# A change to a kernel

A Trainium2 kernel in raw Bass. Each change is traced through the code before it is run; then its result is given, and at the end why.

## The inputs

From the reference program:

~~~python
D_MODEL = 1024
BATCH = 1
SEQ = 512
DEPTH = 1
MIX_WIDTH = D_MODEL
CONV_WIDTH = MIX_WIDTH // 2
CONV_GROUPS = 8
CONV_K = 3
MLSTM_HEADS = 4
MLSTM_V_DIM = (MIX_WIDTH - CONV_WIDTH) // MLSTM_HEADS
MLSTM_QK_DIM = MLSTM_V_DIM // 2
CHUNK = 128
D_FF = 2816
FFN_RESIDUAL_SCALE = 0.5
EPS = 1e-6
NEG_INF = -1e30
IN_SIZES = (CONV_WIDTH, CONV_WIDTH, CONV_WIDTH,
            MLSTM_HEADS * MLSTM_QK_DIM, MLSTM_HEADS * MLSTM_QK_DIM,
            MLSTM_HEADS * MLSTM_V_DIM, MLSTM_HEADS * MLSTM_V_DIM,
            2 * MLSTM_HEADS, 2 * MLSTM_HEADS)
W_IN_COLS = sum(IN_SIZES)
N_HEADS = 16
HEAD_DIM = D_MODEL // N_HEADS
D_ATTN = N_HEADS * HEAD_DIM
BLOCK_Q = 128
SB_SCALE = HEAD_DIM ** -0.5
POOL_WINDOWS = (2, 4, 8, 16)
N_POOL_GROUPS = len(POOL_WINDOWS)
D_POOL = D_MODEL
POOL_GROUP_DIM = D_POOL // N_POOL_GROUPS
SPLITS = (D_ATTN, D_ATTN, D_ATTN, D_ATTN, D_POOL, D_POOL, D_MODEL, D_MODEL)
IN_COLS = sum(SPLITS)
_drawn_inputs = setup_inputs
def setup_inputs(seed=0):
    out = dict(first_inputs(seed))
    for name, value in second_inputs(seed + 1).items():
        if name != "x":
            out[name + "_2"] = value
    return out
def setup_inputs(seed=0):
    import zlib
    import numpy as np
    out = dict(_drawn_inputs(seed))
    spreads = {}
    factors = {'conv_b': 4.475,
     'gate_i_bias': 8.0,
     'mlstm_norm': 3.189,
     'norm_ffn2_post': 3.614,
     'norm_gain_2': 8.0,
     'b_ada_2': 8.0,
     'pool_scale_2': 8.0}
    for name, (base, spread) in spreads.items():
        noise = np.random.default_rng([zlib.crc32(name.encode()), seed]).standard_normal(out[name].shape)
        drawn = base * np.exp(spread * noise) if base else spread * noise
        out[name] = __import__('jax').numpy.asarray(drawn.astype(out[name].dtype))
    for name, factor in factors.items():
        out[name] = (out[name] * factor).astype(out[name].dtype)
    return out
~~~

## The kernel

This version passes the check below. Parts that the changes do not touch are left out, as marked.

~~~python
import concourse.bass as bass
from concourse import mybir
from contextlib import ExitStack
fp32 = mybir.dt.float32
f32r = mybir.dt.float32r
bf16 = mybir.dt.bfloat16
ALU = mybir.AluOpType
ACT = mybir.ActivationFunctionType
AX = mybir.AxisListType
P = 128
T = 512
TB = T // P
D = 1024
KD = D // P
FF = 2816
KF = FF // P
SLOT = 2048
# ... lines 18 to 25 stand in the diff
DV = 128
CONV = 512
QO, KO, VO, OO, GO = 3 * CONV, 3 * CONV + 256, 3 * CONV + 512, 3 * CONV + 1024, 3 * CONV + 1536
PAIRS = 8
WINDOWS = (2, 4, 8, 16)
ZSCALE = 0.125
NFO = KF // 2
PLAIN = (2, 2)
SEVEN = tuple(NFO - n for n in PLAIN)
PLAIN_AT, SEVEN_AT = (0, PLAIN[0]), (0, SEVEN[0])
PRODS = 7
S_F1I = 0
S_F1O = S_F1I + 2 * PLAIN[0]
S_MIX = S_F1O + NFO
S_MO = S_MIX + 12
# ... lines 41 to 48 left out
MIXER = [(0, "qk", {6: [("spread",)], 7: [("rows", 0)]}),
         (0, "v", {}),
         (0, "cg", {0: [("rows", 2)], 4: [("S", 0, 0, 0), ("S", 0, 0, 1)], 5: [("S", 0, 0, 2), ("S", 0, 0, 3), ("cols",)], 6: [("prep", 0, 0, 0)],
                    7: [("vt", 0, 0), ("vt", 0, 1), ("prep", 0, 0, 1), ("weigh", 0, 0, 0)]}),
         (0, "o", {0: [("weigh", 0, 0, 1)], 2: [("mm", 0, 0, 0), ("div", 0, 0, 0)], 3: [("S", 0, 1, 0)],
                   4: [("mm", 0, 0, 1), ("S", 0, 1, 1), ("div", 0, 0, 1)], 5: [("S", 0, 1, 2), ("prep", 0, 1, 0)], 6: [("S", 0, 1, 3)],
                   7: [("prep", 0, 1, 1), ("weigh", 0, 1, 0)]}),
         (1, "qk", {0: [("weigh", 0, 1, 1)], 2: [("mm", 0, 1, 0), ("div", 0, 1, 0)], 3: [("prep", 1, 0, 0)], 4: [("mm", 0, 1, 1), ("div", 0, 1, 1)],
                    5: [("hn", 0, 0)], 6: [("hn", 0, 1)]}),
         (1, "v", {0: [("hx", 0, 0), ("hx", 0, 1)], 6: [("S", 1, 0, 0), ("S", 1, 0, 1)],
                   7: [("S", 1, 0, 2), ("hy", 0, 0)]}),
         (0, "hc", {0: [("S", 1, 0, 3), ("hy", 0, 1), ("prep", 1, 0, 1), ("weigh", 1, 0, 0), ("weigh", 1, 0, 1)], 1: [("hz", 0, 0), ("hz", 0, 1)], 2: [("vt", 1, 0), ("vt", 1, 1)],
                    4: [("mm", 1, 0, 0), ("S", 1, 1, 0), ("div", 1, 0, 0)], 5: [("S", 1, 1, 1), ("prep", 1, 1, 0)], 6: [("mm", 1, 0, 1), ("S", 1, 1, 2), ("div", 1, 0, 1)],
                    7: [("S", 1, 1, 3)]}),
         (0, "bg", {0: [("prep", 1, 1, 1), ("weigh", 1, 1, 0)], 1: [("weigh", 1, 1, 1)], 4: [("mm", 1, 1, 0), ("div", 1, 1, 0)],
                    5: [("conv", 0)], 6: [("mm", 1, 1, 1), ("div", 1, 1, 1), ("hn", 1, 0)], 7: [("hn", 1, 1)]}),
         (1, "o", {2: [("hx", 1, 0), ("hx", 1, 1)], 6: [("hy", 1, 0)], 7: [("hy", 1, 1)]}),
# ... lines 66 to 72 stand in the diff
        for step in during[k]:
            if step[0] in ("S", "cols", "vt", "hy"):
                WORK[step] = len(WORK) + 1
MIX_OUT = (0, 2, 3, 1)
PRODUCTS = ("B11", "T1", "T2", "B22", "T3", "B21", "T4")
T_SUMS = {"T1": 1, "T2": 2, "T3": 3, "T4": 4}
S_READY = {"T1": 1, "B22": 2, "T3": 3, "T2": 4}
OPENS = ("B11", "T1", "B21")
RING = (0, 1, 2, 3, 0, 1, 2)
ADA = 3 * D // 4
BANK1, BANK2, BANK5 = (0, 1), 4, 5
MIX_READ = {entry[:2]: n + 1 for n, entry in enumerate(MIXER)}
ATT_PE = {0: [("Q", 0, 0), ("Q", 0, 1), ("PV", 1), ("V",)], 1: [("Q", 0, 2)], 2: [("Q", 0, 3)], 4: [("T", 0, 0), ("Q", 1, 0)],
          5: [("T", 0, 1)], 7: [("Q", 1, 1), ("T", 0, 2), ("Q", 1, 2)], 8: [("T", 0, 3)], 9: [("Q", 1, 3)],
# ... lines 87 to 91 left out
ATT_DVE = {0: [("Q", 0, 0), ("sum", 1), ("gate",), ("Q", 0, 1), ("lo", 0, 0), ("V",)], 1: [("Q", 0, 2)],
           4: [("T", 0, 0), ("Q", 0, 3)], 5: [("T", 0, 1), ("lo", 0, 1), ("Q", 1, 0)], 7: [("T", 0, 2), ("zs",), ("Q", 1, 1)],
           8: [("T", 0, 3), ("Q", 1, 2)], 9: [("Q", 1, 3), ("gal",)], 10: [("T", 1, 0), ("lo", 1, 0)],
           12: [("T", 1, 1), ("k low",), ("sum", 0)], 13: [("T", 1, 2), ("q low",)], 15: [("T", 1, 3), ("lo", 1, 1)]}
# ... lines 96 to 98 left out
        self.engine, self.sem, self.base, self.n, self.i, self.per = engine, sem, 0, 0, None, 0
# ... lines 100 to 111 left out
def program(nc, a, out):
    with ExitStack() as ctx:
        keep = ctx
        def sb(name, shape, dt=fp32, where=None):
            return (where or keep).enter_context(nc.sbuf_tensor(name, shape, dt))
# ... lines 117 to 143 left out
        gmod = sb("gmod", [P, KD])
        cT = sb("cT", [P, 2, TB, 64])
        d4 = sb("d4", [P, 2, TB // 2])
        h4 = sb("h4", [P, HEADS, TB])
        invc = sb("invc", [P, 4, 16])
        h7 = sb("h7", [P, T])
        v4 = sb("v4", [P, TB])
        room = sb("room", [P, 24])
        with ExitStack() as phase:
            hid = sb("hid", [P, KF, T], where=phase)
            up1 = sb("up1", [P, 2, T // 2], where=phase)
            gate1 = sb("gate1", [P, 2, T // 2], where=phase)
            gate2 = sb("gate2", [P, 2, T // 2], where=phase)
# ... lines 157 to 162 stand in the diff
            sl = sb("sl", [P, 3, KD // 2, T // 2], f32r, where=phase)
            t4 = sb("t4", [P, KD // 2, CB], where=phase)
            ada = sb("ada", [P, 3 * D], where=phase)
        with ExitStack() as phase:
            xtok = sb("xtok", [P, TB, D], where=phase)
        with ExitStack() as phase:
            outS = sb("outS", [P, TB, D], where=phase)
            fin = sb("fin", [P, KD, T], where=phase)
            fsq = sb("fsq", [P, 8, T], where=phase)
            facc = sb("facc", [P, 2, T], where=phase)
            fold = sb("fold", [P, T], where=phase)
        with ExitStack() as phase:
            with ExitStack() as inner:
                gh = sb("gh", [P, KD, P], f32r, where=inner)
                gl = sb("gl", [P, KD, P], f32r, where=inner)
            with ExitStack() as inner:
                yh = sb("yh", [P, 2, 2, T], f32r, where=inner)
                yl = sb("yl", [P, 2, 2, T], f32r, where=inner)
# ... lines 181 to 192 left out
            with ExitStack() as inner:
                ql = sb("ql", [P, 2, T], f32r, where=inner)
# ... lines 195 to 198 left out
            with ExitStack() as inner:
                k2m = sb("k2m", [P, 2, T], f32r, where=inner)
                q2m = sb("q2m", [P, 2, T], f32r, where=inner)
# ... lines 202 to 210 left out
        with ExitStack() as phase:
            gah = sb("gah", [P, KD, T], f32r, where=phase)
            gal = sb("gal", [P, KD, T], f32r, where=phase)
            with ExitStack() as inner:
                wTh = sb("wTh", [P, TB, T], f32r, where=inner)
                wTl = sb("wTl", [P, TB, T], f32r, where=inner)
                Gc = sb("Gc", [P, P * TB * (TB + 1) // 2 + 64], where=inner)
                Wt = sb("Wt", [P, P * TB * (TB + 1) // 2], where=inner)
                vph = sb("vph", [P, 2, TB, P], f32r, where=inner)
                vp = sb("vp", [P, 2, TB, P], f32r, where=inner)
                zs = sb("zs", [P, T], where=inner)
                ga = sb("ga", [P, T], where=inner)
                be = sb("be", [P, 2, T], where=inner)
                g1 = sb("g1", [P, 2, T], where=inner)
                q2 = sb("q2", [P, 2, T], f32r, where=inner)
                k2 = sb("k2", [P, 2, T], f32r, where=inner)
                kl = sb("kl", [P, 2, T], f32r, where=inner)
            dh = sb("dh", [P, KD, T], f32r, where=phase)
            dl = sb("dl", [P, KD, T], f32r, where=phase)
            with ExitStack() as inner:
                zb = sb("zb", [P, KD, T], where=inner)
                uS = sb("uS", [P, 2, T], where=inner)
                p1 = sb("p1", [P, 2, T], where=inner)
# ... lines 234 to 238 left out
        ps = ctx.enter_context(nc.psum_tensor("ps", [P, 8, T], fp32))
# ... lines 240 to 242 left out
        slot_used = sem("slot_used")
# ... lines 244 to 248 left out
        x_ready = sem("x_ready")
# ... lines 250 to 252 left out
        var_done, rstd_done, rb_done = sem("var_done"), sem("rstd_done"), sem("rb_done")
        bank_done = sem("bank_done")
# ... lines 255 to 264 left out
        ev_done, rs_done = sem("ev_done"), sem("rs_done")
# ... lines 266 to 322 left out
        def whole(o, last, j):
            return (bank_done, BANKS[o] + j + 1) if j < 7 else (slot_used, last + 1)
        def half_whole(o, last, h, j):
            return (bank_done, BANKS[o] + 8 * h + j + 1) if 8 * h + j < 15 else (slot_used, last + 1)
# ... lines 327 to 331 left out
        NORM = {0: 0, 1: 1, 2: 3, 3: 4, 4: 6, 5: 7, 6: 8, 7: 9}
# ... lines 333 to 358 left out
        def gained_pair(o, h, q):
            c = PAIR[q]
            return by_pair(hid[:, 8 + 4 * h + c // 2, :] if o == 0 else E[:, h, c // 2, :])
        BASE_IN = S_F1I, S_F2I
        AHEAD = {S_MIX + 1: 1, S_F2I + 1: 2}
# ... lines 364 to 367 left out
        def x_turned(h, j):
            return ps[:, X_BANK[h][j // 4 * 2 + j % 2], COLS[ORDER[j] > ORDER[j ^ 2]]]
        def x_pair(h, q):
            c = min(ORDER[q // 2 * 4 + q % 2], ORDER[q // 2 * 4 + q % 2 + 2])
# ... lines 372 to 403 left out
        def _(sp):
# ... lines 405 to 472 left out
            for j, (p, kind, _) in enumerate(MIXER):
                n = S_MIX + j
# ... lines 475 to 512 left out
        double = {S_MIX + j for j, s in enumerate(MIXER) if s[1] == "qk"} | set(range(S_ATT, S_POOL + 2))
# ... lines 514 to 517 left out
        def _(pool):
# ... lines 519 to 545 left out
            def add_residual(stage):
                for h in range(2):
                    for q in range(1, 4):
                        c = PAIR[q]
# ... lines 550 to 565 left out
            pool.wait_ge(slot_used, S_MIX + 2)
# ... lines 567 to 580 left out
            pool.wait_ge(slot_used, S_ATT)
# ... lines 582 to 586 left out
            for j in range(1, KD - 1, 2):
                k = ORDER[j]
                pool.wait_ge(t_done, 8 * T_OF[5] + j + 1)
                nc.gpsimd.tensor_tensor(xT[:, k, :], tt[:, j % 2, :], xT[:, k, :], ALU.add).then_inc(x_odd, 1)
            for h in range(2):
                for q in range(1, 4 - h):
# ... lines 593 to 595 left out
                    nc.gpsimd.tensor_tensor(facc[:, h, :], fsq[:, 4 * h, :] if q == 1 else facc[:, h, :], fsq[:, 4 * h + q, :],
                                            ALU.add).then_inc(acc_step, 1)
                if h == 0:
                    pool.wait_ge(acc_step, ACC[7] + 3)
                    nc.gpsimd.tensor_tensor(fold[:, COLS[0]], facc[:, 0, COLS[0]], facc[:, 0, COLS[1]], ALU.add).then_inc(acc_step, 1)
        @block.scalar
        def _(act):
# ... lines 603 to 607 left out
            def hi(n, i=0):
                step = landed[n] - landed[n - 2] if n >= 2 else 16
                act.wait_ge(raw_full[n % 2], i * step + landed[n])
                if n >= 2:
                    act.wait_ge(slot_used, i * 2 + (n - 1))
# ... lines 613 to 616 left out
            def squares(stage, ready, banks=False):
                for j, k in enumerate(ORDER):
# ... lines 619 to 623 left out
                    elif stage:
                        act.wait_ge(*((acc_step, ACC[stage]) if j == 0 else (sum_done, NORM[stage])))
# ... lines 626 to 629 left out
            def root(stage, h=None):
                act.wait_ge(var_done, NORM[stage] + (h or 0) + 1)
# ... lines 632 to 635 left out
            def pre_norm(stage, pre, x_stage, shift=False):
                squares(stage, lambda j, k: act.wait_ge(*((x_ready, XB[x_stage] + j // 2 + 1) if j % 2 == 0 else (x_odd, XO[x_stage] + j // 2 + 1))))
                root(stage)
                for j, k in enumerate(ORDER):
# ... lines 640 to 644 left out
            def turned_hi(h, j):
                k = ORDER[j]
# ... lines 647 to 654 left out
            def carry_over(stage, last, gain, x_stage, pre_gain):
                o, base = HALVED[stage], 8 * HALVED[stage]
                def squared(h, q):
                    c = PAIR[q]
# ... lines 659 to 666 left out
                def read_out(h, q):
                    for c in range(PAIR[q], PAIR[q] + 2):
                        if h == 0 or c < 7:
                            last = nc.scalar.activation(gained_of(o, h, c), ps[:, c, COLS[h]], ACT.Copy, scale=pcol(gain, c))
                    last.then_inc(ev_done, 1)
# ... lines 672 to 674 left out
                def high(h, q):
                    act.wait_ge(*((x_ready, XB[x_stage] + h + 1) if q == 0 else (x_odd, XO[x_stage] + 3 * h + q)))
                    for k in ORDER[2 * q:2 * q + 2]:
                        nc.scalar.activation(ah[:, k, COLS[h]], xT[:, k, COLS[h]], ACT.Copy, scale=pcol(pre_gain, k)).then_inc(ah_done, 1)
                def next_square(h, q):
                    c = PAIR[q]
                    act.wait_ge(sum_done, NORM[stage] + h + 1)
# ... lines 682 to 716 left out
            def ffn(f, stage, base_in, base_out, first):
                def unit(j, i=0):
                    act.wait_ge(hid_ready, i * 2 + (f * NFO + j + 1))
                    if j >= 2:
                        act.wait_ge(slot_used, i * 2 + (base_out + j - 1))
# ... lines 722 to 726 left out
                def plain(i, after=True):
                    initial = isinstance(i, int) and i == 0
                    if after and (f or not initial):
                        hi(base_in + 2, i)
                    if initial:
                        root(stage)
                    if initial and not f:
# ... lines 734 to 738 left out
                    if after and (f or not initial):
# ... lines 740 to 751 left out
                def pair(i, par, begin=False, end=False):
# ... lines 753 to 765 left out
                    if begin:
                        act.wait_ge(slot_used, base_out)
# ... lines 768 to 811 left out
                act.wait_ge(slot_used, base_out - 1)
# ... lines 813 to 831 left out
                if not f:
                    act.wait_ge(ada_step, 8)
                    hi_ahead(S_MIX + 1)
# ... lines 835 to 877 left out
            carry_over(1, S_MIX - 1, "norm_ffn1_post", 1, "norm_mix_pre")
# ... lines 879 to 882 left out
            def mixer_step(kind, *step):
                if kind == "spread":
                    hi(S_MIX + 2)
# ... lines 886 to 928 left out
            for n, (p, what, during) in enumerate(MIXER):
                b = 2 * (n % 2) if n else 6
                for k in range(KD):
                    if k == 3 and n and MIXER[n - 1][1] != "qk":
                        hi(S_MIX + n + 1)
                    for step in during.get(k, ()):
                        mixer_step(*step)
                if what == "qk":
                    if n:
                        hi(S_MIX + n + 2)
# ... lines 939 to 950 left out
            act.wait_ge(slot_used, S_MO)
# ... lines 952 to 967 left out
            def att_step(step, r):
# ... lines 969 to 1005 left out
                elif kind == "v2":
                    act.wait_ge(slot_used, r * 2 + (S_ATT + 2))
                    nc.scalar.activation(v2[:], ps[:, 2, :], ACT.Copy).then_inc(ve_done, 1)
                elif kind == "sz":
                    act.wait_ge(slot_used, r * 2 + (S_ATT + 2))
# ... lines 1011 to 1018 left out
            def hi_half(n, half, i=0):
                at = (OTHER, FIRST)[half]
                if half == 0:
                    act.wait_ge(raw_full[n % 2], i * (landed[n] - landed[n - 2]) + landed[n])
                    act.wait_ge(slot_used, i * 2 + (n - 1))
                nc.scalar.activation(wh[n % 2][:, at], raw[n % 2][:, at], ACT.Copy).then_inc(hi_done if half else hi_front, 1)
            def read_k(i):
                act.wait_ge(slot_used, i * 2 + (S_ATT + 1))
# ... lines 1027 to 1056 left out
            def pool_slot(j):
                kind, g = POOL_ORDER[j]
                b = 2 * (j % 2)
                act.wait_ge(slot_used, S_POOL + j + 1)
# ... lines 1061 to 1096 left out
            def branches(c):
                first, last = (isinstance(c, int) and c == x for x in (0, 3))
                for j in range(4):
                    n = S_FIN + j
                    act.wait_ge(raw_full[n % 2], c * 32 + landed[n + 2])
                    act.wait_ge(slot_used, c * 4 + (n + 1))
# ... lines 1103 to 1122 left out
            def final_square(h, q):
                c = PAIR[q]
                act.wait_ge(x_ready, XB[4] + 8 * h + 2 * q + 2)
                nc.scalar.activation(by_pair(fsq[:, 4 * h + q, :]), xT[:, c:c + 2, COLS[h]], ACT.Square).then_inc(sq_done, 1)
            def last_square(c):
                act.wait_ge(x_ready, XB[4] + 8 + 6 + c + 1)
                nc.scalar.activation(fsq[:, 7, COLS[c]], xT[:, PAIR[3] + c, COLS[1]], ACT.Square).then_inc(sq_done, 1)
# ... lines 1130 to 1134 left out
            for q in range(4):
                final_square(0, q)
                for c in range(2):
                    gained(0, PAIR[q] + c)
            for q in range(2):
                final_square(1, q)
                for c in range(2):
                    gained(1, PAIR[q] + c)
            root(7, 0)
            act.wait_ge(rstd_done, NORM[7] + 1)
# ... lines 1145 to 1147 left out
            for c in range(2):
                gained(1, PAIR[2] + c)
            for c in range(2):
                last_square(c)
                gained(1, PAIR[3] + c)
            root(7, 1)
            act.wait_ge(rstd_done, NORM[7] + 2)
# ... lines 1155 to 1157 left out
        def _(dve):
            chain = Chain(dve, dve_self)
            def lo(n, i=0):
                dve.wait_ge(hi_done, i * 2 + (n + 1))
                nc.vector.tensor_tensor(wl[n % 2][:], raw[n % 2][:], wh[n % 2][:].bitcast(fp32), ALU.subtract).then_inc(lo_done, 2 if n + 1 in AHEAD else 1)
# ... lines 1163 to 1165 left out
            def inverse(stage, bank):
                dve.wait_ge(sum_done, NORM[stage] + 1)
                if stage in (0, 4):
                    chain.link(nc.vector.tensor_scalar(v4[:], ps[:, bank, 0:T:P], 1.0 / D, EPS, ALU.mult, ALU.add))
                    nc.vector.reciprocal(r4[:], v4[:]).then_inc(var_done, 1)
                    chain.link(nc.vector.tensor_scalar(v4[:], v4[:], EPS, None, ALU.mult))
                    return
                if stage == 5:
                    chain.link(nc.vector.scalar_tensor_tensor(r4[:], ps[:, bank, 0:T:P], 1.0 / D, v4[:], ALU.mult, ALU.add))
                else:
                    chain.link(nc.vector.tensor_scalar(r4[:], ps[:, bank, 0:T:P], 1.0 / D, EPS, ALU.mult, ALU.add))
                nc.vector.reciprocal(r4[:], r4[:]).then_inc(var_done, 1)
            def variance(stage, bank, spread=True):
                inverse(stage, bank)
                dve.wait_ge(*((rb_done if spread else rstd_done), NORM[stage] + 1))
            def half_variance(stage, bank, h):
                dve.wait_ge(sum_done, NORM[stage] + h + 1)
                part = r4[:, 2 * h:2 * h + 2]
                if stage == 1:
                    chain.link(nc.vector.scalar_tensor_tensor(part, ps[:, bank, 0:2 * P:P], 1.0 / D, v4[:, 2 * h:2 * h + 2], ALU.mult, ALU.add))
                else:
                    chain.link(nc.vector.tensor_scalar(part, ps[:, bank, 0:2 * P:P], 1.0 / D, EPS, ALU.mult, ALU.add))
                nc.vector.reciprocal(part, part).then_inc(var_done, 1)
            def pre_norm(stage, pre, gain, between, shift=False):
                inverse(stage, 6)
                between()
                dve.wait_ge(rb_done, NORM[stage] + 1)
                def scaled(j):
                    if j >= 2:
                        dve.wait_ge(a_ready, READY[pre] + j - 1)
                    k = ORDER[j]
                    nc.vector.scalar_tensor_tensor(tt[:, j % 2, :], xT[:, k, :], gain(k), ps[:, 6, :], ALU.mult, ALU.mult).then_inc(t_done, 1)
                scaled(0)
                for j, k in enumerate(ORDER):
# ... lines 1200 to 1207 left out
            def turned_lo(h, j):
                k = ORDER[j]
# ... lines 1210 to 1215 left out
            def carry_over(stage, last, gain, x_stage, pre, pre_gain, early):
                o, base = HALVED[stage], 8 * HALVED[stage]
                def squares_added(h, q):
                    dve.wait_ge(sq_done, 8 * stage + 4 * h + q + 1)
                    if h or q == 2:
                        dve.wait_ge(*((sum_done, NORM[stage] + 1) if q == 1 else (acc_step, ACC[stage] + 2 * h + 1)))
                    nc.vector.tensor_tensor(acc[:], sq_of(o, h, 0) if q == 1 else acc[:], sq_of(o, h, q), ALU.add).then_inc(acc_step, 1)
                def normed(h, q):
# ... lines 1224 to 1227 left out
                    dve.wait_ge(ev_done, base + n + 1)
                    dve.wait_ge(*((rb_done, NORM[stage] + h + 1) if q == 0 else (rs_done, 2 * o + h + 1)))
                    spread = ps[:, (7, 5)[h], COLS[0]] if q == 0 else rstd[:, COLS[h]]
                    target = by_pair(tt[:, q % 2, :])
                    if n == 4:
                        nc.vector.tensor_tensor(target[:, 0, :], gained_of(o, 1, 6), spread, ALU.mult)
                        nc.vector.scalar_tensor_tensor(target[:, 1, :], h7[:, COLS[0]], pcol(gain, 7), spread, ALU.mult, ALU.mult).then_inc(t_done, 1)
                    else:
                        nc.vector.tensor_tensor(target, gained_pair(o, h, q), spread.unsqueeze(1).to_broadcast([P, 2, T // 2]),
                                                ALU.mult).then_inc(t_done, 1)
                def added(h):
                    c = PAIR[0]
                    dve.wait_ge(t_done, base + 4 * h + 1)
                    nc.vector.tensor_tensor(xT[:, c:c + 2, COLS[h]], by_pair(tt[:, 0, :]), xT[:, c:c + 2, COLS[h]], ALU.add).then_inc(x_ready, 1)
                def low(h, q):
                    for j in (2 * q, 2 * q + 1):
                        k = ORDER[j]
# ... lines 1245 to 1258 left out
                half_variance(stage, 7, 0)
# ... lines 1260 to 1270 left out
                half_variance(stage, 5, 1)
# ... lines 1272 to 1289 left out
            def add_squares(stage):
                for j in range(1, 7):
                    dve.wait_ge(sq_done, 8 * stage + j + 1)
                    dve.wait_ge(*((sum_done, NORM[stage]) if j == 1 else (acc_step, ACC[stage] + j - 1)))
                    nc.vector.tensor_tensor(acc[:], sq[:, 0, :] if j == 1 else acc[:], sq[:, j % 2, :], ALU.add).then_inc(acc_step, 1)
            def post_norm(stage, o, last, gain, x_stage):
                add_squares(stage)
                variance(stage, 7)
                def scaled(j):
                    if j >= 2:
                        dve.wait_ge(*((x_ready, XB[x_stage] + j // 2) if j % 2 == 0 else (x_odd, XO[x_stage] + j // 2)))
                    k = ORDER[j]
# ... lines 1302 to 1304 left out
                def added(j):
                    k = ORDER[j]
# ... lines 1307 to 1315 left out
                for j in range(5, 8):
                    dve.wait_ge(sq_done, 8 * 6 + j + 1)
                    dve.wait_ge(*((sum_done, NORM[6]) if j == 5 else (acc_step, ACC[6] + j - 5)))
                    nc.vector.tensor_tensor(acc[:], sq6(4) if j == 5 else acc[:], sq6(j), ALU.add).then_inc(acc_step, 1)
            def ffn(f, stage, base_in, base_out, first):
                r2 = rstd[:].unsqueeze(1).to_broadcast([P, 2, T])
                r_half = [rstd[:, COLS[h]].unsqueeze(1).to_broadcast([P, 2, T // 2]) for h in range(2)]
                def unit(j, i=0):
                    dve.wait_ge(rhi_done, i * 2 + ((R_F1, R_F2)[f] + j + 1))
                    nc.vector.tensor_tensor(rl(j), hid[:, bass.ds(i * 4 + 2 * j, 2), :], rh(j).bitcast(fp32), ALU.subtract).then_inc(rlo_done, 1)
                first_pair = SEVEN_AT[f]
                last = first_pair + SEVEN[f] - 1
                def scaled_gate(i):
                    dve.wait_ge(slot_used, i * 2 + (base_in + 1))
                    bank = 6 if isinstance(i, int) and i == 0 else 0
                    nc.vector.tensor_tensor(gt, ps[:, bank:bank + 2, :], r2, ALU.mult).then_inc(gt_done, 1)
                def plain_hidden(i):
                    dve.wait_ge(silu_done, i + (PLAIN_AT[f] + 1))
                    dve.wait_ge(slot_used, i * 2 + (base_in + 2))
# ... lines 1335 to 1343 stand in the diff
                    scaled_gate(i)
                    plain_hidden(i)
                    if f or not initial:
                        lo(base_in + 3, i)
                def low(k, i, n):
                    dve.wait_ge(p_hi, i * 2 * PRODS + (PRODS * n + k + 1))
                    nc.vector.tensor_tensor(ring_of(wl, f, k), weight_of(f, PRODUCTS[k]), ring_of(wh, f, k).bitcast(fp32), ALU.subtract).then_inc(p_lo, 1)
                def weight_sum(name, i, n, before=True):
                    if name == "T3" or before:
                        dve.wait_ge(p_lo, i * 2 * PRODS + (PRODS * n + {"T1": -2, "T2": -4, "T3": 2, "T4": 0}[name]))
                    for block in {"T1": ("B11", "B12"), "T2": ("B22",), "T3": (), "T4": ("B21",)}[name]:
                        dve.wait_ge(raw_block[block], i * 32 + 16 * (n + 1))
                    if name == "T4" or name == "T2":
                        dve.wait_ge(t_sum, i * 8 + (4 * n + (1 if name == "T2" else 2)))
# ... lines 1358 to 1462 left out
                lo(base_out + 1)
                def modulation(i, b):
                    cols = ada[:, bass.ds(i * ADA, ADA)]
# ... lines 1466 to 1479 left out
                with dve.Fori(0, 4) as i:
                    if not f:
                        chain.enter(i, 6)
                    for j in range(2):
                        lo(base_out + j + 2, i)
# ... lines 1485 to 1489 left out
                lo(base_out + 10)
                unit(10)
                first()
                if not f:
                    lo_ahead(S_MIX + 1)
                lo(base_out + 11)
# ... lines 1496 to 1514 left out
            lo(1)
            for q in (2, 3):
                x_copy(1, q)
            for j in range(1, 7):
                if j == 2:
                    lo(2)
# ... lines 1521 to 1532 left out
                for q in range(4):
                    cols = slice(32 * q, 32 * q + HEADS)
                    last = nc.vector.tensor_tensor(gl[:, :, cols], gw[:, :, HEADS * q:HEADS * q + HEADS],
                                                   gh[:, :, cols].bitcast(fp32), ALU.subtract)
                last.then_inc(gw_lo, 1)
            def first_bank():
                dve.wait_ge(*whole(2, S_ATT - 1, 0))
                nc.vector.tensor_copy(h7[:], ps[:, 7, :]).then_inc(h7_done, 1)
            ffn(0, 0, S_F1I, S_F1O, gates_lo)
            carry_over(1, S_MIX - 1, "norm_ffn1_post", 1, 1, "norm_mix_pre", early=False)
            def mixer_step(kind, *step):
                if kind == "ada":
                    dve.wait_ge(ada_mm, 1)
                    chain.link(nc.vector.tensor_tensor(mod[:], ps[:, 0, 0:24], par[:, col["b_ada_2"]:col["b_ada_2"] + 24], ALU.add))
# ... lines 1547 to 1553 stand in the diff
                    dve.wait_ge(gate_mm, 1)
                    nc.vector.tensor_tensor(zrow, ps[:, 4, :], rstd[:], ALU.mult).then_inc(zr_done, 1)
                    dve.wait_ge(z_done, 1)
                    nc.vector.scalar_tensor_tensor(lrow, zrow, -1.0, zrow, ALU.mult, ALU.min).then_inc(abs_done, 1)
                elif kind == "rows" and step[0] == 1:
                    dve.wait_ge(ln_done, 1)
                    chain.link(nc.vector.scalar_tensor_tensor(frow, zrow[64:128, :], 0.0, lrow[64:128, :], ALU.min, ALU.subtract))
                    f, r = slice(0, 32), slice(32, 64)
                    zeros = zero1[0:32, :].to_broadcast([32, T])
                    zeros_r = zero1[32:64, :].to_broadcast([32, T])
                    nc.vector.tensor_tensor_scan(brow[f, :], frow[f, :], zeros, 0.0, ALU.add, ALU.add)
                    chain.link(nc.vector.tensor_tensor_scan(brow[r, ::-1], frow[r, ::-1], zeros_r, 0.0, ALU.add, ALU.add))
                    chain.link(nc.vector.tensor_tensor(crow, zrow[0:64, :], brow, ALU.subtract))
                    nc.vector.tensor_tensor_scan(mrow[f, :], crow[f, :], crow[f, :], NEG, ALU.max, ALU.max)
# ... lines 1568 to 1638 left out
                elif kind == "split":
                    unit = MIX_OUT[step[0]]
                    dve.wait_ge(rhi_done, R_MO + step[0] + 1)
                    nc.vector.tensor_tensor(yl[:, step[0], :, :], y_unit[unit], yh[:, step[0], :, :].bitcast(fp32),
                                            ALU.subtract).then_inc(rlo_done, 1)
            for n, (p, what, during) in enumerate(MIXER):
                b = 2 * (n % 2) if n else 6
                for k in range(KD):
                    if k == 3 and n and MIXER[n - 1][1] != "qk":
                        lo(S_MIX + n + 1)
                    for step in during.get(k, ()):
                        mixer_step(*step)
                dve.wait_ge(slot_used, S_MIX + n + 1)
                sums, r2 = ps[:, b:b + 2, :], rstd[:].unsqueeze(1).to_broadcast([P, 2, T])
# ... lines 1653 to 1664 stand in the diff
                    dve.wait_ge(edges, 1)
                    for h in range(2):
                        own, other = HALF[h], HALF[1 - h]
                        nc.vector.tensor_tensor(k2m[other, h, :], kS[own, :], k2m[own, h, :].bitcast(fp32), ALU.subtract)
                        last = nc.vector.tensor_tensor(ql[own, h, :], qS[own, :], q2m[own, h, :].bitcast(fp32), ALU.subtract)
                    last.then_inc(qk_lo, 1)
                elif what == "v":
                    if p:
                        dve.wait_ge(wk_free, WORK["vt", 0, 1])
                    nc.vector.tensor_tensor(vT[:], sums, r2, ALU.mult).then_inc(pf_done, 1)
                elif what == "o":
                    nc.vector.tensor_tensor(sgo[:, 2 * p:2 * p + 2, :], sums, r2, ALU.mult).then_inc(pf_done, 1)
                elif what == "cg":
                    if p:
                        dve.wait_ge(*evacuated[0, "hc"])
                    nc.vector.tensor_tensor(cgS[:], sums, rsq.unsqueeze(1).to_broadcast([P, 2, T]), ALU.mult).then_inc(pf_done, 1)
                elif what == "hc":
                    dve.wait_ge(*evacuated[p, "cg"])
                    dve.wait_ge(edges, 1)
                    nc.vector.tensor_tensor(ux[:, :, 1:T + 1], cgS[:], sums, ALU.mult).then_inc(pf_done, 1)
                elif what == "bg":
                    nc.vector.tensor_tensor((yA, yB)[p][:, 0:2, :], ct[:], sums, ALU.mult).then_inc(pf_done, 1)
            for j in range(2):
# ... lines 1688 to 1691 left out
                lo(S_MO + j + 1)
            lo(S_MO + 3)
            lo_ahead(S_F2I + 1)
            lo(S_MO + 4)
# ... lines 1696 to 1707 left out
            def att_step(step, r):
# ... lines 1709 to 1751 left out
                elif kind == "lo":
# ... lines 1753 to 1795 left out
            lo(S_ATT + 2)
# ... lines 1797 to 1830 left out
            lo(S_POOL + 3)
# ... lines 1832 to 1836 left out
            for j in range(3, 8):
                lo(S_POOL + j + 1)
# ... lines 1839 to 1843 left out
            for g in range(4):
                if g < 3:
                    dve.wait_ge(pw_mm, g + 1)
                else:
                    dve.wait_ge(slot_used, S_FIN)
# ... lines 1849 to 1856 left out
                if g == 1:
                    lo(S_FIN)
# ... lines 1859 to 1861 left out
            lo(S_FIN + 1)
# ... lines 1863 to 1866 left out
            def branches(c):
                last = isinstance(c, int) and c == 3
                for j in range(4):
                    n = S_FIN + j
                    if j == 3:
                        dve.wait_ge(sm_done, c * 2 + 2)
                        dve.wait_ge(slot_used, c * 4 + (n + 1))
# ... lines 1874 to 1876 left out
                    if j == 1:
                        dve.wait_ge(sm_done, c * 2 + 1)
                        dve.wait_ge(mg_done, c)
                        dve.wait_ge(slot_used, c * 4 + (n + 1))
# ... lines 1881 to 1892 left out
            for j in range(2):
                lo(S_OUT + j + 2)
            def new_x(h, j):
                k = ORDER[j]
                dve.wait_ge(*half_whole(3, S_END - 1, h, j))
                nc.vector.scalar_tensor_tensor(xT[:, k, COLS[h]], ps[:, k, COLS[h]], mod[:, 16 + k:17 + k], xT[:, k, COLS[h]],
                                               ALU.mult, ALU.add).then_inc(x_ready, 1)
            def read_out(n):
                dve.wait_ge(ot_mm, OT_DVE[n])
                nc.vector.tensor_scalar(outS[:, n, 0:D // 2], ps[:, OUT_BANKS[n % 2][0], :], r4[:, n:n + 1], None, ALU.mult).then_inc(otv_done, 1)
            for j in range(KD):
                new_x(0, j)
            for j in range(5):
                new_x(1, j)
            half_variance(7, 7, 0)
            new_x(1, 5)
            dve.wait_ge(rstd_done, NORM[7] + 1)
            read_out(0)
            read_out(1)
            for j in (6, 7):
                new_x(1, j)
            half_variance(7, 0, 1)
            dve.wait_ge(rstd_done, NORM[7] + 2)
            read_out(2)
            read_out(3)
        @block.tensor
        def _(pe):
            def three(bank, w, m, start, stop, shared=False):
                nc.tensor.matmul(bank, w[0], m[0], start=start, stop=False, skip_group_check=shared)
                nc.tensor.matmul(bank, w[0], m[1], start=False, stop=False, skip_group_check=shared)
                return nc.tensor.matmul(bank, w[1], m[0], start=False, stop=stop, skip_group_check=shared)
            def in_slot(n, i, banks, moving, steps=None, ready=None, each=2, free=None):
                for j, k in enumerate(ORDER):
                    if steps:
                        steps(j)
                    if j == 0:
                        if free:
                            free()
                        pe.wait_ge(lo_done, i * each + (n + 1))
# ... lines 1932 to 1937 left out
                last.then_inc(slot_used, 1)
            def out_slot(n, i, moving, ready, first=False, blocks=range(KD), before=None):
# ... lines 1940 to 1948 left out
                end.then_inc(slot_used, 1)
            def last_slot(n, moving, ready, o, stage, before=None, whole_bank=None):
                pe.wait_ge(lo_done, n + 1)
                pe.wait_ge(rlo_done, ready)
                for j, c in enumerate(ORDER):
# ... lines 1954 to 1957 left out
                    end.then_inc(bank_done if j < 7 else slot_used, 1)
# ... lines 1959 to 1961 left out
                sums(stage, 7)
# ... lines 1963 to 1965 left out
            def last_halves(n, moving, ready, o, stage):
                pe.wait_ge(lo_done, n + 1)
                pe.wait_ge(rlo_done, ready)
                for h in range(2):
                    for j, c in enumerate(ORDER):
                        if h:
                            pe.wait_ge(ev_done, 8 * o + j // 2 + 1)
# ... lines 1973 to 1976 left out
                        end.then_inc(bank_done if 8 * h + j < 15 else slot_used, 1)
                        if h and j == 1:
                            pe.wait_ge(h7_done, o + 1)
                            half_sums(stage, 7, 0)
                        elif h and j == 3:
                            half_spread(stage, 7, 0)
            def half_sums(stage, bank, h):
                o = HALVED[stage]
                for step in range(2):
                    if step == 0:
                        pe.wait_ge(acc_step, ACC[stage] + 2 * h + 2)
                    else:
                        pe.wait_ge(sq_done, 8 * stage + 4 * h + 4)
                    source = acc[:] if step == 0 else sq_of(o, h, 3)
                    for n in range(4):
                        last = nc.tensor.matmul(ps[:, bank, n % 2 * P:(n % 2 + 1) * P], source[:, n * P:(n + 1) * P], ones[:],
                                                start=step == 0 and n == 0, stop=step == 1 and n == 3)
                last.then_inc(sum_done, 1)
# ... lines 1995 to 2001 left out
            def half_spread(stage, bank, h):
                pe.wait_ge(rstd_done, NORM[stage] + h + 1)
                for b in range(2):
                    last = nc.tensor.transpose(ps[:, bank, b * P:(b + 1) * P], r4[:, 2 * h + b:2 * h + b + 1].to_broadcast([P, P]), ident[:])
                last.then_inc(rb_done, 1)
            def half_slot(n, h, j, banks):
                k = ORDER[j]
# ... lines 2009 to 2013 left out
                if h == 1 and j == KD - 1:
                    last.then_inc(slot_used, 1)
# ... lines 2016 to 2019 left out
            def sums(stage, bank):
# ... lines 2021 to 2030 left out
            def spread(stage, bank):
                pe.wait_ge(rstd_done, NORM[stage] + 1)
                for b in range(TB):
                    last = nc.tensor.transpose(ps[:, bank, b * P:(b + 1) * P], r4[:, b:b + 1].to_broadcast([P, P]), ident[:])
                last.then_inc(rb_done, 1)
            def ffn(f, pre, stage, base_in, base_out, o):
# ... lines 2037 to 2041 left out
                def first_pairs():
# ... lines 2043 to 2053 left out
                    def vectors_and_sums(j):
# ... lines 2055 to 2060 left out
                        elif j == 7:
                            sums(stage, 4)
                    in_slot(base_in + 1, 0, 2, (ah, al), steps=vectors_and_sums)
                    def spread_here(j):
                        if j == 2:
                            spread(stage, 4)
# ... lines 2067 to 2091 left out
                            for kk in range(KD // 2):
                                last = nc.tensor.matmul(ps[:, bank, COLS[nb]], ring_of(wl, f, k)[:, kk, nb * P:(nb + 1) * P], high[:, kk, :],
                                                        start=False, stop=kk == KD // 2 - 1, skip_group_check=True)
                        last.then_inc(p_used, 1)
                def norm(k):
                    if f and k == 3:
                        pe.wait_ge(acc_step, ACC[4] + 2)
                        next_sums(1, 4)
                    elif k == 5:
                        spread(stage, 4)
                def pair_halves():
                    pe.wait_ge(rs_done, 2 * 1 + 1)
                    pe.wait_ge(ev_done, 8 * 1 + 5)
                    pe.wait_ge(lo_done, base_in + 2)
# ... lines 2106 to 2121 stand in the diff
                    for j in range(KD):
                        norm(j)
                        half_slot(base_in + 1, 1, j, 2)
                if f:
                    pair_halves()
                    with pe.Fori(1, PLAIN[f]) as i:
                        plain(i)
                else:
                    first_pairs()
                products(0, 0, begin=True)
                products(0, 1)
                with pe.Fori(1, SEVEN[f] // 2) as i:
                    products(i, 0)
                    products(i, 1)
# ... lines 2136 to 2153 left out
                if f:
                    last_slot(base_out + 10, (rh(0), rl(0)), R_F2 + 11, o, stage + 1,
                              lambda: pe.wait_ge(h7_done, o + 1))
                    spread(stage + 1, 7)
                else:
                    last_halves(base_out + 10, (rh(0), rl(0)), R_F1 + 11, o, stage + 1)
            def turn_x(h, tiles, blocks=range(2)):
                for b in blocks:
                    pe.wait_ge(x_in[2 * h + b], 16)
                    for j in tiles:
                        k = ORDER[j]
# ... lines 2165 to 2180 left out
            def mixer_step(kind, *step):
                if kind == "ada":
                    pe.wait_ge(ada_step, 8)
                    for j in range(4 * step[0], 4 * step[0] + 4):
                        last = nc.tensor.matmul(ps[:, 0, j:j + P], ada[:, j * P:(j + 1) * P], ones[:], start=True, stop=True)
                    if step[0] == 5:
                        last.then_inc(ada_mm, 1)
                elif kind == "sums":
# ... lines 2189 to 2191 left out
                elif kind == "spread":
                    spread(2, 5)
# ... lines 2194 to 2230 left out
                elif kind == "hy":
                    p, h = step
                    pe.wait_ge(hn_done, 2 * p + h + 1)
                    bank = use_work(kind, *step)
                    for b in range(TB):
                        last = nc.tensor.transpose(bank[:, b * P:(b + 1) * P], hs[:, h, b * P:(b + 1) * P], ident[:])
                    last.then_inc(wk_mm, 1)
            pe.wait_ge(rs_done, 1)
            pe.wait_ge(ev_done, 6)
            pe.wait_ge(lo_done, S_MIX + 2)
            pe.wait_ge(gw_lo, 1)
            for h in range(2):
                for j, k in enumerate(ORDER):
# ... lines 2244 to 2259 stand in the diff
                half_slot(S_MIX + 1, 1, j, 2)
            for n, (p, what, during) in list(enumerate(MIXER))[2:]:
                if n >= 3:
                    pe.wait_ge(*evacuated[MIXER[n - 2][:2]])
                if n == 2:
                    pe.wait_ge(mod_done, 1)
                def steps(k):
                    for step in during.get(k, ()):
                        mixer_step(*step)
                in_slot(S_MIX + n, 0, 2 * (n % 2), (ah, al), steps=steps)
            def free(c):
                if c == 4:
                    pe.wait_ge(wk_free, len(WORK))
# ... lines 2273 to 2295 left out
            spread(6, 6)
# ... lines 2297 to 2369 left out
            for g in range(4):
# ... lines 2371 to 2380 left out
                last.then_inc(pw_mm if g < 3 else slot_used, 1)
# ... lines 2382 to 2407 left out
            def chunk(h, j):
                c = ORDER[j]
# ... lines 2410 to 2415 left out
                end.then_inc(bank_done if 8 * h + j < 15 else slot_used, 1)
# ... lines 2417 to 2421 left out
            def final_sums(bank, source, first, last):
                for b in range(2):
                    end = nc.tensor.matmul(ps[:, bank, b * P:(b + 1) * P], source[:, b * P:(b + 1) * P], ones[:],
                                           start=first and b == 0, stop=last and b == 1)
                if last:
                    end.then_inc(sum_done, 1)
# ... lines 2428 to 2438 left out
            pe.wait_ge(acc_step, ACC[7] + 4)
            final_sums(7, fold[:, COLS[0]], True, True)
            chunk(1, 5)
            pe.wait_ge(t_done, base + 8)
            pe.wait_ge(x_ready, XB[4] + 8 + 4)
            turn(0, 0)
            turn(1, 0)
            pe.wait_ge(var_done, NORM[7] + 1)
            turn(1, 1)
            chunk(1, 6)
            chunk(1, 7)
            pe.wait_ge(t_done, base + 12)
            pe.wait_ge(ota_done, 1)
            turn(2, 1)
            pe.wait_ge(acc_step, ACC[7] + 6)
            pe.wait_ge(x_ready, XB[4] + 8 + 5)
            final_sums(0, facc[:, 1, COLS[0]], True, False)
            final_sums(0, facc[:, 1, COLS[1]], False, False)
            for c in range(2):
                pe.wait_ge(sq_done, 8 * 7 + 8 + c)
                final_sums(0, fsq[:, 7, COLS[c]], False, c == 1)
            pe.wait_ge(ota_done, 2)
            turn(3, 1)
            pe.wait_ge(t_done, base + 16)
            pe.wait_ge(otv_done, 1)
            turn(2, 0)
            pe.wait_ge(otv_done, 2)
            turn(3, 0)
def kernel(**inputs):
    import numpy as np
    import concourse.bacc as bacc
    from concourse import mybir as m
    from concourse.bass_utils import run_bass_kernel_spmd as run
    nc = bacc.Bacc("TRN2", target_bir_lowering=False, num_devices=1)
    arrays, aps = {}, {}
    for name, value in inputs.items():
        value = np.ascontiguousarray(value)
# ... lines 2476 to 2480 left out
~~~

## The check

Each version is built for the chip and then run in the instruction-level simulator with its race detector on. The run must end, and the outputs must be finite and agree with the reference within bounds. A version can fail by a data race, a semaphore race, a deadlock, NaN or inf, wrong values, a read of memory that it has not written, or a refusal by the build. The simulator fills memory that was never written with NaN and refuses most reads of bytes that still belong to an earlier tile.

## Change 1, to the kernel above

~~~diff
--- before.py
+++ after.py
@@ -18,8 +18,8 @@
 CB = SLOT // KD
 EPS = 1e-6
 NEG = -1e30
-ORDER = [7, 6, 5, 4, 0, 1, 2, 3]
-PAIR = [6, 4, 0, 2]
+ORDER = [7, 6, 5, 4, 2, 3, 0, 1]
+PAIR = [6, 4, 2, 0]
 COLS = slice(0, T // 2), slice(T // 2, T)
 HEADS = 4
 DK = 64
@@ -66,7 +66,7 @@
          (1, "cg", {0: [("hz", 1, 0)], 1: [("hz", 1, 1)], 2: [("split", 0)], 4: [("split", 1)]}),
          (1, "hc", {}),
          (1, "bg", {0: [("conv", 1)]})]
-V_STEPS = {1: [("sums",)], 3: [("ada", 0), ("ada", 1), ("spread",)], 4: [("ada", 2), ("ada", 3)], 5: [("ada", 4), ("ada", 5)]}
+V_STEPS = {1: [("sums",)], 3: [("ada", 0), ("spread",), ("ada", 1)], 4: [("ada", 2), ("ada", 3)], 5: [("ada", 4), ("ada", 5)]}
 WORK = {}
 for _, _, during in MIXER:
     for k in sorted(during):
@@ -157,6 +157,7 @@
             with ExitStack() as inner:
                 ada_raw = sb("ada_raw", [P, 2, KD // 2, ADA], where=inner)
             with ExitStack() as inner:
+                sb("beside", [P, 1024], where=inner)
                 xh = sb("xh", [P, SLOT], f32r, where=inner)
                 xl = sb("xl", [P, SLOT], f32r, where=inner)
             sh = sb("sh", [P, 3, KD // 2, T // 2], f32r, where=phase)
@@ -1335,9 +1336,11 @@
                     nc.vector.tensor_tensor(hid[:, bass.ds(i * 2, 2), :], sg, ps[:, 2:4, :], ALU.mult).then_inc(hid_ready, 1)
                 def plain(i):
                     initial = isinstance(i, int) and i == 0
-                    if initial:
+                    if initial and not f:
                         inverse(stage, 4)
                     lo(base_in + (2 if f or not initial else 3), i)
+                    if initial and f:
+                        inverse(stage, 4)
                     if initial:
                         dve.wait_ge(rb_done, NORM[stage] + 1)
                         chain.link(nc.vector.tensor_copy(rstd[:], ps[:, 4, :]))
@@ -1547,7 +1550,9 @@
                     chain.link(nc.vector.tensor_scalar(gmod[:], mod[:, 8:16], 1.0, None, ALU.add))
                     nc.vector.tensor_tensor(gmod[:], gmod[:], par[:, col["norm_gain_2"]:col["norm_gain_2"] + 8], ALU.mult).then_inc(mod_done, 1)
                 elif kind == "spread":
-                    variance(2, 5)
+                    inverse(2, 5)
+                    lo(S_MIX + 2)
+                    dve.wait_ge(rb_done, NORM[2] + 1)
                     chain.link(nc.vector.tensor_copy(rstd[:], ps[:, 5, :]))
                     chain.link(nc.vector.tensor_tensor(rsq, rstd[:], rstd[:], ALU.mult))
                 elif kind == "rows" and step[0] == 0:
@@ -1653,12 +1658,11 @@
                 if what == "qk":
                     if p:
                         dve.wait_ge(wk_free, WORK["S", 0, 1, TB - 1])
-                    if n == 0:
-                        dve.wait_ge(slot_used, S_MIX + 2)
                     nc.vector.tensor_tensor(kS[:], ps[:, b + 1, :], rstd[:], ALU.mult)
                     nc.vector.scalar_tensor_tensor(qS[:], ps[:, b, :], ZSCALE, rstd[:], ALU.mult, ALU.mult).then_inc(pf_done, 1)
-                    lo(S_MIX + n + 2)
-                    if n == 0:
+                    if n:
+                        lo(S_MIX + n + 2)
+                    else:
                         mixer_step("ada")
                         mixer_step("rows", 1)
                     dve.wait_ge(qk_hi, p + 1)
@@ -2106,16 +2110,17 @@
                     for j in range(KD):
                         pe.wait_ge(a_ready, READY[pre] + j + 1)
                         half_slot(base_in, 0, j, 6)
-                        if j == 5:
-                            half_spread(3, 5, 1)
+                        if j == 3:
+                            pe.wait_ge(ev_done, 8 * 1 + 6)
+                            half_sums(3, 5, 1)
                         if j % 2:
                             if j == 1:
-                                pe.wait_ge(ev_done, 8 * 1 + 8)
+                                pe.wait_ge(ev_done, 8 * 1 + 7)
                                 pe.wait_ge(hid_ready, PLAIN[0])
                             for u in (j - 1, j):
                                 half_slot(base_in + 1, 0, u, 2)
                         if j == 3:
-                            half_sums(3, 5, 1)
+                            half_spread(3, 5, 1)
                     for j in range(KD):
                         pe.wait_ge(a_ready, READY[pre] + 8 + j + 1)
                         half_slot(base_in, 1, j, 6)
@@ -2244,16 +2249,17 @@
                     pe.wait_ge(a_ready, READY[1] + 8 * h + j + 1)
                     half_slot(S_MIX, h, j, 6)
                     last = three(ps[:, 4, COLS[h]], (gh[:, k, :], gl[:, k, :]), (ah[:, k, COLS[h]], al[:, k, COLS[h]]), j == 0, j == KD - 1)
-                    if h == 0 and j == 5:
-                        half_spread(1, 5, 1)
+                    if h == 0 and j == 3:
+                        half_sums(1, 5, 1)
                     if h == 0 and j % 2:
                         if j == 1:
-                            pe.wait_ge(ev_done, 8)
+                            pe.wait_ge(ev_done, 7)
                         for u in (j - 1, j):
                             half_slot(S_MIX + 1, 0, u, 2)
                     if h == 0 and j == 3:
-                        half_sums(1, 5, 1)
+                        half_spread(1, 5, 1)
             last.then_inc(gate_mm, 1)
+            pe.wait_ge(ev_done, 8)
             for j in range(KD):
                 for step in V_STEPS.get(j, ()):
                     mixer_step(*step)
~~~

### Trace

1. The diff, hunk by hunk.
 - `ORDER`/`PAIR`: blocks 2,3 now come before 0,1. This touches every loop over model blocks, and every PSUM bank indexed by block, that goes by `ORDER` or `PAIR`.
 - `V_STEPS`: `spread` moves between `ada 0` and `ada 1` (banks 0 and 5).
 - `beside`: 4 KiB placed ahead of `xh`, `xl`.
 - `plain` on DVE: for f=1, `lo` now precedes `inverse(stage, 4)`.
 - Mixer "spread" on DVE: `variance` is split, with `lo(S_MIX + 2)` between its parts.
 - Mixer "qk", n=0: the wait `slot_used, S_MIX + 2` goes, and `lo` is kept only for n>0.
 - `pair_halves` on PE: `half_sums`/`half_spread` move earlier, and the `ev_done` wait becomes 15 instead of 16.
 - Mixer start on PE: the same move, with `ev_done` 7 instead of 8, then `ev_done` 8 after the gates.

2. Do the new `ev_done` counts free the right banks? `read_out(h, q)` reads banks `PAIR[q]`, `PAIR[q]+1`, one increment per q. For h=1 the increments 5, 6, 7, 8 now free banks 6/7, 4/5, 2/3, 0/1. `half_slot(S_MIX + 1, 0, u, 2)` writes banks 2 and 3 and waits for 7. Bank 5 needs 6, which 7 implies. Bank 0, for the `ada` matmuls, is protected by the added `pe.wait_ge(ev_done, 8)`. In `pair_halves`, 8+7 covers banks 2/3 and 8+6 covers bank 5. These counts match the new order.

3. Can the earlier `half_spread` hang? At j=3 PE has consumed `a_ready` 4, and `half_sums` asks for the same squares as before. `half_spread` then waits for `rstd_done`, which needs `half_variance(stage, 5, 1)` on DVE and `root` on ACT. The printed parts of that chain need no PE work later than `half_sums`. The exact DVE and ACT sequence in `carry_over` is left out, so no cycle is shown.

4. Moved `lo(S_MIX + 2)`: ACT's "spread" step begins with `hi(S_MIX + 2)`, which needs `slot_used` S_MIX+1. PE raises that at h=1, j=7 of `half_slot(S_MIX, ...)`, before any `V_STEPS`. DVE does `inverse`, giving `var_done`, and only then waits for `hi_done`, so `root` and `hi` can both finish in either order. The overwritten `wl` slot has parity S_MIX, whose last reader is slot S_MIX. Slot S_MIX+1 reads `xh` and `xl` instead. That closes.

5. Removed wait at n=0: the loop still waits `slot_used, S_MIX + n + 1` = S_MIX+1, which covers banks 6 and 7. `kS`, `qS` can now be written while PE still reads `ada`. Whether they share bytes depends on allocations that are left out. The `mod_done` wait before n=2 still protects bank 0.

6. f=1 `plain`: ACT runs `hi(base_in + 2)` before `root`, and slot `base_in` completes before `norm(5)` spreads. DVE waiting for `hi_done` first therefore has its producer ahead of it.

7. `beside`: `ada_raw` takes 24 KiB in its scope; 4+8+8 = 20 KiB stays below that, so the peak does not grow. `xh` now lies over `sh` 1 and 2, and `xl` over `sl` 0 and 1. The guards on the first writes of `sh`, `sl` are only partly printed; no fault is shown.

8. Now the unchanged code that uses the order. `last_halves` waits `8 * o + j // 2 + 1` and writes bank `ORDER[j]`; `PAIR[j//2]` agrees for j=4..7 (2,3,0,1). `last_square(c)` waits for `x_ready` 8+6+c+1, that is `new_x(1, 6+c)`, block `ORDER[6+c]` = c = `PAIR[3]+c`. Both agree.

9. The tail on PE uses a literal bank. `final_sums(0, facc[:, 1, COLS[0]], True, False)` writes `ps[:, 0, 0:256]`. It comes after `pe.wait_ge(x_ready, XB[4] + 8 + 5)`. That value means eight increments of `new_x(0, ·)` and five of `new_x(1, ·)`, j=0..4. Under the old order `ORDER[4]` = 0, so the fifth was exactly the last read of bank 0. Under the new order j=4 is block 2. Bank 0 is block `ORDER[6]`, read by `new_x(1, 6)` as `ps[:, 0, COLS[1]]`, whose increment is 8+7.

10. Does something else order `final_sums(0)` after `new_x(1, 6)`?
 - `acc_step` ACC[7]+6 comes from Pool's h=1 sums, q=1 and 2. Their newest square is `final_square(1, 2)`, which waits for `x_ready` 8+2*2+2 = 14, so only `new_x(1, 5)`.
 - `t_done` base+12 counts `gained` for h=0 (8) and h=1 q=0,1 (4), all before `last_square`.
 - `ota_done` 1 is an ACT output copy. ACT first needs `new_x(1, 6)` at `last_square(0)`, after `gained(1, PAIR[2] + c)`.
 - `sq_done` 8*7+8 would prove it, since `last_square(0)` is the eighth stage-7 square. That wait stands after the first two `final_sums(0, ...)` calls, so four matmuls have already been issued into bank 0.
 None closes the gap.

11. The timeline fits an overlap. DVE does `new_x(1, 5)`, `read_out(0)`, `read_out(1)`, then `new_x(1, 6)`. PE has issued `chunk(1, 6)` and `chunk(1, 7)`, then `turn(2, 1)`, then the bank-0 sums, with no tie to DVE's two `read_out` calls or the `new_x` after them. The sums write columns 0:256 and DVE reads 256:512, so the bytes differ. The Trainium skill's PSUM page says TensorE writes and VectorE accesses in one bank and quadrant collide even at disjoint columns; both span all 128 partitions. `first_mm` clears bits, not data, so values alone might survive.

12. Weighing. The early waits were renumbered correctly, and steps 3, 5 and 7 leave only unprinted details. The tail keeps `XB[4] + 8 + 5`, the old position of bank 0, although block 0 has moved to position 6. PE's write to bank 0 and DVE's read of bank 0 in `new_x(1, 6)` are then unordered. A PSUM bank conflict reported as a data race is the forecast.

Verdict before the run: it fails with a data race (chance of passing: 8 in 100).

### Result

The version failed with a data race.

~~~text
PsumBankConflict: PSUM bank conflict (core 0): PE WRITE(ps) and the earlier DVE READ(ps) both use PSUM bank 0, partitions 0-31, and nothing orders them: the earlier instruction is DVE instruction #1204 and engine PE is only synchronized with DVE instructions through #1201.
Prior Instruction I-4599 : DVE TensorScalarPtr wait:S[bank_done]>=52 out=[dt.float32@xT_set+256:[[4096, 128], [1, 256]]] in=[dt.float32@ps_set+256:[[4096, 128], [1, 256]], dt.float32@mod_set+16:[[24, 128], [1, 1]], dt.float32@xT_set+256:[[4096, 128], [1, 256]]] op0=AluOpType.mult reverse0=False op1=AluOpType.add reverse1=False apply_transpose=False is_tensor_scalar_addr=False is_scalar_tensor_tensor=True is_tensor_tensor_scan=False negate_second_output=False  update:S[x_ready]++1
Current Instruction I-11148 :  PE Matmult wait:S[x_ready]>=25 out=[dt.float32@ps_set:[[4096, 128], [1, 128]]] in=[dt.float32@ones_set:[[128, 128], [1, 128]], dt.float32@facc_set+512:[[1024, 128], [1, 128]]] start_tensor_calc=True stop_tensor_calc=False tile_size=(128, 128) tile_position=(0, 0) 
~~~

## Trying a fix

Steps 9 and 10 found this. PE's `x_ready` >= 25 is `XB[4] + 8 + 5`, so `XB[4]` is 12; the DVE read of `ps_set+256` with `mod_set+16` is `new_x(1, 6)`, whose increment makes 27. The bank-0 wait needs `8 + 7`.

~~~diff
--- before.py
+++ after.py
@@ -2458,5 +2458,5 @@
             turn(2, 1)
             pe.wait_ge(acc_step, ACC[7] + 6)
-            pe.wait_ge(x_ready, XB[4] + 8 + 5)
+            pe.wait_ge(x_ready, XB[4] + 8 + 7)
             final_sums(0, facc[:, 1, COLS[0]], True, False)
             final_sums(0, facc[:, 1, COLS[1]], False, False)
~~~

Count 27 orders the last read of bank 0 before `final_sums(0, ...)`. No printed cycle arises: `new_x(1, 6)` needs `chunk(1, 6)`, and the two `read_out` calls before it likely need only `turn(0, 0)` and `turn(1, 0)`, all issued earlier on PE. The wait before `turn(0, 0)` concerns the unchanged first four blocks. A left-out literal that depends on the old order remains the main risk, but the run already reached the tail. Chance of passing: 88 in 100.

The patched version passed the check.

The pass confirms that count 27 closes the conflict; the patched version was not run on a chip. It cures the fault with just the order needed and keeps each hunk. Given up is any start of the bank-0 sums before `read_out(0)`, `read_out(1)` and `new_x(1, 6)`. Moving the first `sq_done` wait ahead of the sums would order them too. What the `read_out` calls wait for was a guess at left-out lines.

## Why change 1 failed

A TensorE write and a VectorE read of one bank and quadrant need an order even at disjoint columns; the message and the Trainium skill's PSUM page say so. Before the change, the fifth upper-half `new_x` was bank 0's last reader, so the literal wait protected it. On a chip, overlap raises `PSUM_COLLISION` and mostly spoils the read. Whether they would overlap in time was not run.

The trace in hindsight. The forecast was right, and steps 9 and 10 decided it.

One detail of step 2 is false: for h=1, `if h == 0 or c < 7` makes `read_out` skip block 7, so `read_out(1, 0)`, which makes `ev_done` increment 5, does not itself read bank 7. That block is taken from `h7`, and PE waits for `h7_done` in `last_halves`. The verdict does not rest on it.

Steps 3, 5 and 7 rested on left-out lines: the `carry_over` sequence, the allocation of `kS` and `qS`, and the guards on `sh` and `sl`. Step 10 did not have the code that increments `ota_done`; the message settles that it gave PE no order past #1201. The patched version keeps the early hunks and passes, which settles those doubts for the simulator only, and for the hunks together.

To carry over. When a block order that also selects PSUM banks is permuted, check every literal bank number whose safety rested on a counted wait: find which block the count now covers and whether it is still the last reader of that bank.
